# A change to a kernel

A Trainium2 kernel in Tile. Each change is traced through the code before it is run; then its result is given, and at the end why.

## The inputs

From the reference program:

~~~python
D_MODEL = 1024
BATCH = 1
SEQ = 512
DEPTH = 1
MIX_WIDTH = D_MODEL
ATTN_WIDTH = MIX_WIDTH // 2
SSM_WIDTH = MIX_WIDTH - ATTN_WIDTH
HEAD_DIM = 64
N_HEADS = ATTN_WIDTH // HEAD_DIM
DILATED_BRANCHES = ((128, 1), (512, 4), (2048, 16))
BLOCK = 128
SSM_GROUP = 16
N_SSM_GROUPS = SSM_WIDTH // SSM_GROUP
STATE_DIM = 64
D_FF = 2816
IN_WIDTH = 3 * ATTN_WIDTH + SSM_WIDTH
NORM_EPS = 1e-6
DT_MIN = 1e-3
DT_MAX = 1e-1
kernel_name = "hybrid_dilated_alibi_attn_s5_macaron_layer"
_drawn_inputs = setup_inputs
def setup_inputs(seed: int = 0) -> dict:
    key = jax.random.key(seed)
    ks = jax.random.split(key, 24)
    f32 = jnp.float32
    L = DEPTH
    def nrm(k, shape, scale):
        return jax.random.normal(k, shape, f32) * scale
    def gain(k):
        return 1.0 + 0.05 * jax.random.normal(k, (L, D_MODEL), f32)
    n_idx = jnp.arange(STATE_DIM, dtype=f32)
    a_re = -0.5 + 0.01 * jax.random.normal(ks[9], (L, N_SSM_GROUPS, STATE_DIM), f32)
    a_im = math.pi * n_idx + 0.01 * jax.random.normal(ks[10], (L, N_SSM_GROUPS, STATE_DIM), f32)
    log_dt = jax.random.uniform(ks[11], (L, N_SSM_GROUPS), f32,
                                math.log(DT_MIN), math.log(DT_MAX))
    return {
        "x": jax.random.normal(ks[0], (BATCH, SEQ, D_MODEL), f32),
        "ffn1_pre_g": gain(ks[1]),
        "ffn1_w_in": nrm(ks[2], (L, D_MODEL, 2 * D_FF), D_MODEL ** -0.5),
        "ffn1_w_out": nrm(ks[3], (L, D_FF, D_MODEL), D_FF ** -0.5),
        "ffn1_post_g": gain(ks[4]),
        "mix_pre_g": gain(ks[5]),
        "w_mix_in": nrm(ks[6], (L, D_MODEL, IN_WIDTH), D_MODEL ** -0.5),
        "a_re": a_re,
        "a_im": a_im,
        "log_dt": log_dt,
        "b_re": nrm(ks[12], (L, N_SSM_GROUPS, STATE_DIM, SSM_GROUP), (2 * SSM_GROUP) ** -0.5),
        "b_im": nrm(ks[13], (L, N_SSM_GROUPS, STATE_DIM, SSM_GROUP), (2 * SSM_GROUP) ** -0.5),
        "c_re": nrm(ks[14], (L, N_SSM_GROUPS, SSM_GROUP, STATE_DIM), (2 * STATE_DIM) ** -0.5),
        "c_im": nrm(ks[15], (L, N_SSM_GROUPS, SSM_GROUP, STATE_DIM), (2 * STATE_DIM) ** -0.5),
        "d_skip": nrm(ks[16], (L, SSM_WIDTH), 1.0),
        "w_glu": nrm(ks[17], (L, SSM_WIDTH, SSM_WIDTH), SSM_WIDTH ** -0.5),
        "b_glu": nrm(ks[18], (L, SSM_WIDTH), 0.01),
        "w_mix_out": nrm(ks[19], (L, MIX_WIDTH, D_MODEL), MIX_WIDTH ** -0.5),
        "mix_post_g": gain(ks[20]),
        "ffn2_pre_g": gain(ks[21]),
        "ffn2_w_in": nrm(ks[22], (L, D_MODEL, 2 * D_FF), D_MODEL ** -0.5),
        "ffn2_w_out": nrm(ks[23], (L, D_FF, D_MODEL), D_FF ** -0.5),
        "ffn2_post_g": gain(ks[7]),
    }
def setup_inputs(seed=0):
    import zlib
    import numpy as np
    out = dict(_drawn_inputs(seed))
    spreads = {}
    factors = {'a_re': 64.0,
     'b_re': 2.797,
     'b_im': 2.776,
     'c_re': 2.782,
     'c_im': 2.766,
     'b_glu': 23.458,
     'ffn2_post_g': 3.628}
    for name, (base, spread) in spreads.items():
        noise = np.random.default_rng([zlib.crc32(name.encode()), seed]).standard_normal(out[name].shape)
        drawn = base * np.exp(spread * noise) if base else spread * noise
        out[name] = __import__('jax').numpy.asarray(drawn.astype(out[name].dtype))
    for name, factor in factors.items():
        out[name] = (out[name] * factor).astype(out[name].dtype)
    return out
~~~

## The kernel

This version passes the check below. Parts that the changes do not touch are left out, as marked.

~~~python
import math
from contextlib import ExitStack
import concourse.bass as bass
import concourse.tile as tile
from concourse import mybir
from concourse.masks import make_identity
F32 = mybir.dt.float32
F32R = mybir.dt.float32r
I32 = mybir.dt.int32
AF = mybir.ActivationFunctionType
ALU = mybir.AluOpType
AX = mybir.AxisListType
PSUM = bass.MemoryType.PSUM
DRAM = bass.MemoryType.DRAM
P = 128
S = 512
D = 1024
KD = D // P
FF = 2816
NF = FF // P
FMAIN = ((0, 7), (7, 7), (14, 4))
NT = 4
FLAST = ((0, 6), (6, 6), (12, 6))
QOFF = (0, 128, 384, 768, 1280)
RING = 8
HT = S // 2
H = 8
E = 64
NP = 16
T = 4
NCH = S // T
SC = 8
SI = NCH // SC
EPS = 1e-6
BIG = 1e30
class Layer:
    def __init__(self, ctx, tc, a):
        self.tc, self.nc, self.a = tc, tc.nc, a
        pool = lambda n, b, **k: ctx.enter_context(tc.tile_pool(name=n, bufs=b, **k))
        self.cst = pool("cst", 1)
        self.big = pool("big", 6)
        self.wp = pool("wp", 2)
        self.tp = pool("tp", 4)
        self.sp = pool("sp", 2)
        self.ps = pool("ps", 8, space=PSUM)
        self.dr = pool("dr", 1, space=DRAM)
        nc = self.nc
        self.ident = self.cst.tile([P, P], F32, name="ident")
        make_identity(nc, self.ident)
        self.ones = self.cst.tile([P, 2], F32, name="ones")
        nc.vector.memset(self.ones, 1.0)
        self.mhalf = self.cst.tile([P, 4], F32, name="mhalf")
        nc.scalar.activation(out=self.mhalf, in_=self.ones[:, :1].to_broadcast([P, 4]), func=AF.Copy, scale=-0.5)
        self.sm = self.cst.tile([P, 52], F32, name="sm")
        self.gh = self.cst.tile([P, 52], F32, name="gh")
    def g(self, i, k, half=False):
        return (self.gh if half else self.sm)[:, 8 * i + k:8 * i + k + 1]
    def b16(self, name, dt=F32):
        return self.big.tile([P, KD, S], dt, name=name, tag="b16")
    def ktiles(self, name, dt=F32):
        t = self.b16(name, dt)
        f = lambda k: t[:, k]
        f.pair = lambda s: t[:, s]
        return f
    def bank(self, name):
        return self.ps.tile([P, S], F32, name=name, tag="bank")
    def tmp(self, name, dt=F32):
        return self.tp.tile([P, S], dt, name=name, tag="tmp")
    def wtiles(self, n, into=None):
        raw = self.wp.tile([P, 1024], F32, name="wraw", tag="wraw", bufs=3)
        if into is None:
            into = [self.wp.tile([P, 1024], F32R, name=t, tag=t, bufs=4) for t in ("whi", "wlo")]
        return [t[:, :n] for t in (raw, *into)]
    def wsplit(self, raw, hi, lo, pool=False, fix=lambda i: i):
        fix(self.nc.scalar.copy(out=hi, in_=raw))
        eng = self.nc.gpsimd if pool else self.nc.vector
        fix(eng.tensor_tensor(out=lo, in0=raw, in1=hi.bitcast(F32), op=ALU.subtract))
    def load(self, src, shape, into=None, pool=False):
        raw, hi, lo = self.wtiles(shape[0] * shape[1], into)
        self.nc.sync.dma_start(out=raw, in_=src)
        self.wsplit(raw, hi, lo, pool)
        v = lambda t: t.rearrange("p (k m) -> p k m", m=shape[1])
        return v(hi), v(lo)
    def tail_weights(self, pool):
        self.tw = [pool.tile([P, KD * NT * P], F32R, name="tw", tag=f"tw{i}", bufs=1) for i in range(2)]
    def load_tail(self, src, c, pool):
        sl = slice(c * 2 * NT * P, (c + 1) * 2 * NT * P)
        self.load(src[c], (2 * NT, P), [t[:, sl] for t in self.tw], pool)
    def fix(self, i):
        return self.tc.keep_in_program_order(i)
    def dma(self, **k):
        return self.fix(self.nc.sync.dma_start(**k))
    def mm(self, *a, fixed=True, **k):
        i = self.nc.tensor.matmul(*a, **k)
        if fixed:
            self.fix(i)
    def mm3(self, out, lh, ll, rh, rl, first, last, fixed=True):
        self.mm(out, lhsT=lh, rhs=rh, start=first, stop=False, fixed=fixed)
        self.mm(out, lhsT=lh, rhs=rl, start=False, stop=False, fixed=fixed)
        self.mm(out, lhsT=ll, rhs=rh, start=False, stop=last, fixed=fixed)
    def mmk(self, o, w, xh, xl, fixed=True, hooks={}):
        for k in range(KD):
            self.mm3(o, w[0][:, k], w[1][:, k], xh(k), xl(k), k == 0, k == KD - 1, fixed)
            if k in hooks:
                hooks[k]()
    def split(self, hi, lo, src, scale=None, fix=lambda i: i):
        nc = self.nc
        if scale is None:
            nc.scalar.copy(out=hi, in_=src)
            nc.vector.tensor_tensor(out=lo, in0=src, in1=hi.bitcast(F32), op=ALU.subtract)
        else:
            fix(nc.scalar.activation(out=hi, in_=src, func=AF.Copy, scale=scale))
            fix(nc.vector.scalar_tensor_tensor(out=lo, in0=src, scalar=scale, in1=hi.bitcast(F32),
                                               op0=ALU.mult, op1=ALU.subtract))
    def sq_acc(self, acc, src, first, eng=None, fix=lambda i: i):
        nc = self.nc
        t = acc
        if not first:
            t = self.tmp("sq")[:, :src.shape[-1]]
        fix(nc.scalar.activation(out=t, in_=src, func=AF.Square))
        if not first:
            i = (eng or nc.vector).tensor_tensor(out=acc, in0=acc, in1=t, op=ALU.add)
            if eng is nc.gpsimd:
                self.fix(i)
    def fold(self, acc, eng, fix):
        fix(eng.tensor_tensor(out=acc[:, :HT], in0=acc[:, :HT], in1=acc[:, HT:], op=ALU.add))
    def rstd(self, acc, y4, r, h0=0, h1=4, folded=False):
        nc = self.nc
        n = h1 - h0
        y = y4[:, h0:h1]
        def sums(more=(), fix=lambda i: i, fixp=None):
            st = self.bank("st")
            if folded and not more:
                self.fold(acc, nc.gpsimd, fixp or fix)
            t = [acc[:, 0 if folded else h0 * P:], *more]
            for i, ti in enumerate(t):
                for b in range(n):
                    self.mm(st[:, 2 * b:2 * b + 2], lhsT=ti[:, b * P:(b + 1) * P], rhs=self.ones,
                            start=i == 0 and b == 0, stop=i == len(t) - 1 and b == n - 1)
            v = self.sp.tile([P, 4], F32, name="nv", tag="nv")[:, :n]
            fix(nc.vector.tensor_scalar(out=v, in0=st[:, 0:2 * n:2], scalar1=1.0 / D, scalar2=EPS,
                                        op0=ALU.mult, op1=ALU.add))
            (fixp or fix)(nc.gpsimd.tensor_tensor(out=y, in0=v, in1=self.mhalf[:, :n], op=ALU.pow))
        def spread(fix=lambda i: i):
            rp = self.bank("rp")
            for b in range(n):
                self.mm(rp[:, b * P:(b + 1) * P], lhsT=y[:, b:b + 1].to_broadcast([P, P]),
                        rhs=self.ident, start=True, stop=True)
            if r is not None:
                fix(nc.scalar.copy(out=r[:, h0 * P:h1 * P], in_=rp[:, :n * P]))
            return rp[:, :n * P]
        return sums, spread
    def rtiles(self):
        return (self.cst.tile([P, 4], F32, name="r4", tag="r4", bufs=2),
                self.cst.tile([P, S], F32, name="rs", tag="rstd", bufs=2))
    def acct(self):
        return self.cst.tile([P, S], F32, name="acc", tag="acc", bufs=3)
# ... lines 158 to 206 left out
    def boundary(self, y, tail, ipost, half, inext, chunks):
# ... lines 208 to 213 left out
        n4, nr = self.rtiles()
        o = [self.bank("first") for _ in w]
        p4 = self.sp.tile([P, 4], F32, name="p4", tag="p4")
        bank, acc = [None], [self.acct(), self.acct()]
# ... lines 218 to 220 left out
        def product(h, m):
            if m % 2 == 0 or m == 7:
                bank[0] = self.bank("yt").rearrange("p (m t) -> p m t", m=2)
            b = bank[0][:, m % 2 if m < 6 else 0]
            for k in range(NT):
                th, tl = tail(k)
                self.mm3(b, tw[0][:, m, k], tw[1][:, m, k], th[:, hs[h]], tl[:, hs[h]], k == 0, k == NT - 1)
            return bank[0]
        def gather(h, m, n, b, fix=lambda i: i):
            ym = y.pair(slice(m, m + n))[:, :, hs[h]]
            fix(nc.vector.tensor_tensor(out=ym, in0=b[:, :n], in1=ym, op=ALU.add))
        def squares(h, m, n, eng, fix=lambda i: i):
            m2 = slice(m % 2, m % 2 + n)
            t = (acc[h] if m == 0 else self.tmp("sq")).rearrange("p (m t) -> p m t", m=2)[:, m2]
            fix(nc.scalar.activation(out=t, in_=y.pair(slice(m, m + n))[:, :, hs[h]], func=AF.Square))
            if m and eng:
                ac = acc[h].rearrange("p (m t) -> p m t", m=2)[:, m2]
                (fix if eng is V else fx)(eng.tensor_tensor(out=ac, in0=ac, in1=t, op=ALU.add))
            return t.rearrange("p m t -> p (m t)")
        def prep(h, k, fix=lambda i: i):
            t = y(k)[:, hs[h]]
            xk = self.x(k)[:, hs[h]]
            fix(nc.vector.scalar_tensor_tensor(out=t, in0=t, scalar=self.g(ipost, k, half), in1=rr[h],
                                               op0=ALU.mult, op1=ALU.mult))
            fix(nc.vector.tensor_tensor(out=xk, in0=t, in1=xk, op=ALU.add))
            self.split(xh(k)[:, hs[h]], xl(k)[:, hs[h]], xk, self.g(inext, k), fix)
            self.sq_acc(acc2[:, hs[h]], xk, k == 0, nc.gpsimd)
        def begin(h, k, only=None):
            for i in range(len(w)) if only is None else (only,):
                self.mm3(o[i][:, hs[h]], w[i][0][:, k], w[i][1][:, k], xh(k)[:, hs[h]], xl(k)[:, hs[h]],
                         k == 0, k == KD - 1)
        V, G, fx = nc.vector, nc.gpsimd, self.fix
# ... lines 253 to 296 left out
    def ffn_chunks(self, w_in):
        return [w_in[c] for c in (0, NF, 1, NF + 1)]
    def ffn(self, n, first, scope, params):
# ... lines 300 to 304 left out
        o0, _, r, late = first
# ... lines 306 to 311 left out
        step = lambda: next(hook, None)
# ... lines 313 to 317 left out
        def products(f):
            o[f] = []
            for i, c in enumerate((f, NF + f)):
                w = self.ahead.pop(0) if self.ahead else self.load(w_in[c], (KD, P), pool=i == 1)
                b = self.bank("gu")
                self.mmk(b, w, self.xh, self.xl, hooks=between.get((f, i), other[i]))
                o[f].append(b)
        def hidden(f):
            gt, ut = self.tmp("gt"), self.tmp("ut")
            nc.vector.tensor_tensor(out=gt, in0=o[f][0], in1=r, op=ALU.mult)
            nc.scalar.activation(out=gt, in_=gt, func=AF.Silu)
            nc.vector.tensor_tensor(out=ut, in0=o[f][1], in1=r, op=ALU.mult)
            nc.vector.tensor_tensor(out=ut, in0=ut, in1=gt, op=ALU.mult)
            self.split(ah(f % RING), al(f % RING), ut)
        def outp(i):
            f0, nf = FMAIN[i]
            for m in range(KD):
                wh, wl = self.load(w_out[m][:, f0:f0 + nf, :].rearrange("p k m -> p (k m)"), (nf, P), pool=m % 2 == 1)
                b = self.bank("yo")
                for k in range(nf):
                    s = (f0 + k) % RING
                    self.mm3(b, wh[:, k], wl[:, k], ah(s), al(s), k == 0, k == nf - 1)
                if i == 0:
                    nc.scalar.copy(out=y(m), in_=b)
                else:
                    nc.vector.tensor_tensor(out=y(m), in0=b, in1=y(m), op=ALU.add)
# ... lines 344 to 359 left out
        for f in range(NF):
# ... lines 361 to 376 left out
            if f == NF - NT:
# ... lines 378 to 380 left out
                self.tail_weights(scope.enter_context(self.tc.tile_pool(name="bd" + n, bufs=1)))
            if f >= NF - NT:
                self.load_tail(w_tail, f - (NF - NT), f % 2 == 1)
        tail = lambda k: (ah((NF - NT + k) % RING), al((NF - NT + k) % RING))
# ... lines 385 to 388 left out
    def tokens_first(self, scope):
        nc = self.nc
        pool = scope.enter_context(self.tc.tile_pool(name="fin", bufs=1))
        xt = self.ktiles("xt")
        self.xt = lambda b, d: xt(2 * b + d)
        self.gt = pool.tile([P, 2, S], F32, name="gt")
# ... lines 395 to 402 left out
    def finish(self, y, tail):
        nc, V, fx = self.nc, self.nc.vector, self.fix
        tw = [t.rearrange("p (k d c) -> p k d c", k=NT, d=2) for t in self.tw]
        sums = self.sp.tile([P, 4, 2], F32, name="sums", tag="sums")
        rs = self.sp.tile([P, 4], F32, name="rs", tag="rs")
        o, yg = {}, {}
        def product(b, d, k0=0, k1=NT):
            if k0 == 0:
                o[b, d] = self.bank("yt")
            ts = slice(b * P, (b + 1) * P)
            for k in range(k0, k1):
                th, tl = tail(k)
                self.mm3(o[b, d], th[:, ts], tl[:, ts], tw[0][:, k, d], tw[1][:, k, d], k == 0, k == NT - 1)
        def gather(b, d):
            fx(V.tensor_tensor(out=y(b, d), in0=o[b, d], in1=y(b, d), op=ALU.add))
            fx(nc.scalar.activation(out=self.tmp("sq"), in_=y(b, d), func=AF.Square, accum_out=sums[:, b, d:d + 1]))
        def gain(b, d):
            yg[b, d] = self.wp.tile([P, S], F32, name="yg", tag="whi", bufs=4)
            fx(V.tensor_tensor(out=yg[b, d], in0=y(b, d), in1=self.gt[:, d], op=ALU.mult))
        def half_sum(b):
            fx(V.tensor_scalar(out=sums[:, b, :1], in0=sums[:, b, :1], scalar1=4.0 / D, scalar2=4.0 * EPS,
                               op0=ALU.mult, op1=ALU.add))
        def scale(b):
            fx(V.scalar_tensor_tensor(out=sums[:, b, :1], in0=sums[:, b, 1:], scalar=4.0 / D, in1=sums[:, b, :1],
                                      op0=ALU.mult, op1=ALU.add))
            fx(nc.gpsimd.tensor_tensor(out=rs[:, b:b + 1], in0=sums[:, b, :1], in1=self.mhalf[:, :1], op=ALU.pow))
        def final(b, d):
            fx(V.scalar_tensor_tensor(out=yg[b, d], in0=yg[b, d], scalar=rs[:, b:b + 1], in1=self.xt(b, d),
                                      op0=ALU.mult, op1=ALU.add))
            fx((nc.scalar if d else nc.sync).dma_start(
                out=self.a["out"][b * P:(b + 1) * P, d * S:(d + 1) * S], in_=yg[b, d]))
# ... lines 434 to 453 left out
    def ssm_params(self, scope):
        nc, a = self.nc, self.a
        pool, pp = (scope.enter_context(self.tc.tile_pool(name=n, bufs=b)) for n, b in (("prb", 2), ("prm", 1)))
        cnt = [0]
        def new(shape=(NP,), dt=F32, tag=None, bufs=1):
            cnt[0] += 1
            n = tag or f"pp{cnt[0]}"
            return pp.tile([P] + list(shape), dt, name=f"pp{cnt[0]}", tag=n, bufs=bufs)
        V = nc.vector
        tt = lambda o, x, y, op: V.tensor_tensor(out=o, in0=x, in1=y, op=op)
        ts = lambda o, x, s1, s2, o0, o1: V.tensor_scalar(out=o, in0=x, scalar1=s1, scalar2=s2, op0=o0, op1=o1)
        stt = lambda o, x, s, y, o0, o1: V.scalar_tensor_tensor(out=o, in0=x, scalar=s, in1=y, op0=o0, op1=o1)
        MUL, ADD, SUB = ALU.mult, ALU.add, ALU.subtract
        MAGIC = 12582912.0
        ldt, ap, bt, ct = new(), new((2, NP)), new((2, NP, 16)), new((2, NP, 16))
# ... lines 469 to 475 left out
        self.dma(out=ct, in_=a["c_par"])
        def nearest(o, x, scale):
            ts(o, x, scale, MAGIC, MUL, ADD)
            V.tensor_scalar_add(o, o, -MAGIC)
# ... lines 480 to 533 left out
        tt(ab[1][1], e, sn, MUL)
        def cmul(o, x, y, neg_im=False, bc=None):
            shp = [P] + list(o[0].shape[1:])
            t1, t2 = new(shp[1:], tag=f"ct{len(shp)}", bufs=4), new(shp[1:], tag=f"ct{len(shp)}", bufs=4)
# ... lines 538 to 551 left out
        self.pw = self.cst.tile([P, 2, NP, SI], F32, name="pw")
        pw = lambda i: (self.pw[:, 0, :, i], self.pw[:, 1, :, i])
# ... lines 554 to 566 left out
        V.tensor_copy(out=m1[1], in_=ab[1][1])
        den, t0 = new(), new()
# ... lines 569 to 571 left out
        V.reciprocal(out=den, in_=den)
# ... lines 573 to 579 left out
        gb = [pool.tile([P, NP, T, 2, 16], F32, name="gb", tag="b8") for _ in range(2)]
        for q in range(2):
            nc.gpsimd.memset(gb[q], 0.0)
        G = None
        for j in range(T - 1, -1, -1):
            H = tuple(new((NP, 16), tag=f"G{q}", bufs=2) for q in range(2))
            cmul(H, G or (bt[:, 0], bt[:, 1]), ab[1] if G else f, bc=bc16)
            G = H
            yield
            for q in range(2):
                for g in range(2):
                    ps = slice(g * E, (g + 1) * E)
                    nc.scalar.copy(out=gb[q][ps, :, j, g, :], in_=G[q][ps])
            yield
        gbf = [t.rearrange("p n j g c -> p n (j g c)") for t in gb]
        self.w1d = self.dr.tile([P, 2, NP, P], F32, name="w1d")
        self.w2d = self.dr.tile([P, 2, NP, P], F32, name="w2d")
        self.kd = self.dr.tile([32, NP, T, 32], F32, name="kd")
        for q in range(2):
            for n4 in range(0, NP, 4):
                yield
                b = self.bank("w1t")
                for n in range(4):
                    nc.tensor.transpose(b[:, n * P:(n + 1) * P], gbf[q][:, n4 + n], self.ident)
                s = self.tmp("w1s")
                nc.scalar.copy(out=s, in_=b)
                nc.sync.dma_start(out=self.w1d[:, q, n4:n4 + 4].rearrange("p n m -> p (n m)"), in_=s)
        yield
        cz = [new((NP, 2, 16)) for _ in range(2)]
        for q in range(2):
            nc.gpsimd.memset(cz[q], 0.0)
            for g in range(2):
                ps = slice(g * E, (g + 1) * E)
                self.fix(nc.scalar.activation(out=cz[q][ps, :, g, :], in_=ct[ps, q], func=AF.Copy,
                                              scale=1.0 - 2.0 * q))
        czf = [t.rearrange("p n g c -> p n (g c)") for t in cz]
        kt = self.tmp("kt")
        yield
        kb = self.bank("kb")
        for n4 in range(4):
            o = kb[:, n4 * P:(n4 + 1) * P]
            for q in range(2):
                for n in range(4):
                    i = 4 * n4 + n
                    self.mm(o[n * 32:(n + 1) * 32], lhsT=czf[q][:, i], rhs=gbf[q][:, i], start=q == 0, stop=q == 1)
            if n4 == 1:
                yield
        nc.scalar.copy(out=kt, in_=kb)
        yield
        kc = self.bank("kc")
        for n4 in range(4):
            self.fix(nc.tensor.transpose(kc[:, n4 * P:(n4 + 1) * P], kt[:, n4 * P:(n4 + 1) * P], self.ident))
        kf = new((NP, 32))
        self.fix(tt(kf, self.ident[:, 96:P].unsqueeze(1).to_broadcast([P, NP, 32]),
                    dsk.unsqueeze(2).to_broadcast([P, NP, 32]), MUL))
        tt(kf, kc.rearrange("p (n c) -> p n c", c=32), kf, ADD)
        z = [pool.tile([P, NP, T, 2, 16], F32, name="zb", tag="b8") for _ in range(2)]
        for q in range(2):
            nc.gpsimd.memset(z[q], 0.0)
        for d in range(T):
            nc.sync.dma_start(out=self.kd[:, :, d], in_=kf[(T - 1 - d) * 32:(T - d) * 32])
        for t in range(T):
            yield
            w = (new((NP, 16), tag="w2r", bufs=2), new((NP, 16), tag="w2i", bufs=2))
            cmul(w, (ct[:, 0], ct[:, 1]), ab[t + 1], neg_im=True, bc=bc16)
            for q in range(2):
                for g in range(2):
                    ps = slice(g * E, (g + 1) * E)
                    nc.scalar.copy(out=z[q][ps, :, t, g, :], in_=w[q][ps])
        for q in range(2):
            nc.sync.dma_start(out=self.w2d[:, q], in_=z[q].rearrange("p n t g c -> p n (t g c)"))
    def attn_scores(self, ap, hp, qT, kT):
# ... lines 652 to 654 left out
        for _ in range(2):
            b = [self.bank("sc") for _ in range(3)]
            place.append([b[0][:, 384:], b[1][:, :256], b[0][:, :384], b[2]])
        for t in order:
            for i in range(2):
                rows = slice(i * E, i * E + E)
                self.mm(place[i][t], lhsT=qT[rows, t * P:(t + 1) * P], rhs=kT[rows, :(t + 1) * P], start=True, stop=True)
        out = []
        for i in range(2):
            bias = ap.tile([P, S], F32, name="bias", tag="bias", bufs=2)
            nc.sync.dma_start(out=bias, in_=self.a["bias"][2 * hp + i])
            sc = ap.tile([P, 1280], F32, name="sc", tag="sc", bufs=2)
            nm, den, rd = (ap.tile([P, 4], F32, name=n, tag=n, bufs=2) for n in ("nm", "den", "rd"))
            for t in order:
                so = sc[:, QOFF[t]:QOFF[t + 1]]
                nc.vector.tensor_tensor_reduce(out=so, in0=place[i][t], in1=bias[:, 384 - t * P:], scale=1.0,
                                               scalar=3e38, op0=ALU.add, op1=ALU.min, accum_out=nm[:, t:t + 1])
                nc.scalar.activation(out=so, in_=so, func=AF.Exp, bias=nm[:, t:t + 1], scale=-1.0,
                                     accum_out=den[:, t:t + 1])
            nc.vector.reciprocal(out=rd, in_=den)
            for t in range(4):
                so = sc[:, QOFF[t]:QOFF[t + 1]]
                if i == 0:
                    nc.scalar.activation(out=so, in_=so, func=AF.Copy, scale=rd[:, t:t + 1])
                else:
                    nc.vector.tensor_scalar_mul(so, so, rd[:, t:t + 1])
            out.append(sc)
        return out
    def attn_turn(self, ap, sc):
        nc = self.nc
        b = [self.bank("pt") for _ in range(3)]
        pt = ap.tile([P, 1280], F32, name="ptt", tag="ptt", bufs=2)
        place = (0, 512, 1024, 896)
        for kb in (0, 1, 3, 2):
            for t in range(kb, 4):
                i, o = divmod(place[kb] + (t - kb) * P, S)
                c = QOFF[t] + kb * P
                self.fix(nc.tensor.transpose(b[i][:, o:o + P], sc[:, c:c + P], self.ident))
        for i, n in enumerate((512, 512, 256)):
            nc.scalar.copy(out=pt[:, i * S:i * S + n], in_=b[i][:, :n])
        return [pt[:, place[kb]:place[kb] + (4 - kb) * P] for kb in range(4)]
    def attn_values(self, po, pt, vn):
        for kb in range(4):
            for i in range(2):
                self.mm(po[i * E:i * E + E, kb * P:], lhsT=vn[:, kb, i * E:i * E + E], rhs=pt[i][kb],
                        start=kb == 0, stop=kb == 3)
    def mix_chunks(self):
        return [self.a["wmi"][c] for c in range(12, 16)]
    def mix(self, first, scope):
        early = scope.enter_context(ExitStack())
        ap = early.enter_context(self.tc.tile_pool(name="att", bufs=2))
        nc, a, tc = self.nc, self.a, self.tc
        dr = self.dr
        xh, xl = self.xh, self.xl
        o0, r4, r, late = first
        ud = dr.tile([4, P, T, NCH], F32, name="ud")
        def proj(c, hooks={}, w=None):
            w = w or self.load(a["wmi"][c], (KD, P))
            o = self.bank("prj")
            for k in range(KD):
                self.mm3(o, w[0][:, k], w[1][:, k], xh(k), xl(k), k == 0, k == KD - 1)
                if k in hooks:
                    hooks[k]()
                if k == 3 and not hooks:
                    yield
            t = pr[c] = ap.tile([P, S], F32, name="qkvT"[c // 4] + "T", tag="qk", bufs=5)
            if c < 4:
                self.fix(nc.vector.scalar_tensor_tensor(out=t, in0=o, scalar=-0.125, in1=r, op0=ALU.mult, op1=ALU.mult))
            else:
                self.fix(nc.vector.tensor_tensor(out=t, in0=o, in1=r, op=ALU.mult))
            yield
        pr = {}
        um = self.b16("um").rearrange("p (a n) (b c) -> p a (n b) c", a=2, c=P)
        U, M = um[:, 0], um[:, 1]
        self.fix(nc.gpsimd.memset(M, 0.0))
        for j in range(T):
            nc.sync.dma_start(out=M[j * 32:(j + 1) * 32, :, j * 32:],
                              in_=self.kd[:, :, :T - j].rearrange("p n d c -> p n (d c)"))
        for _ in proj(0, {3: late[0], 7: late[1]}):
            pass
        w4 = self.load(a["wmi"][4], (KD, P))
        for m in range(4):
            ut = self.tmp("uT")
            dj = lambda v: v.rearrange("p (c j) -> p j c", j=T)
            nc.vector.tensor_tensor(out=ut.rearrange("p (j c) -> p j c", j=T), in0=dj(o0[m]), in1=dj(r), op=ALU.mult)
            nc.sync.dma_start(out=ud[m].rearrange("p j c -> p (j c)"), in_=ut)
        for j in range(T):
            nc.sync.dma_start(out=U[j * 32:(j + 1) * 32], in_=ud.rearrange("m (n c) j k -> j c (m n) k", c=32)[j])
        w1 = self.b16("w1").rearrange("p (a n) (b c) -> p a (n b) c", a=2, c=P)
        for c in range(2):
            nc.scalar.dma_start(out=w1[:, c], in_=self.w1d[:, c])
        for _ in proj(4, w=w4):
            pass
        def turn_v(hp):
            o = self.bank("vt")
            for b in range(4):
                self.fix(nc.tensor.transpose(o[:, b * P:(b + 1) * P], pr[8 + hp][:, b * P:(b + 1) * P], self.ident))
            vn[hp] = ap.tile([P, 4, P], F32, name="vn", tag="vn", bufs=2)
            nc.scalar.copy(out=vn[hp].rearrange("p b c -> p (b c)"), in_=o)
        Hs = self.b16("Hs").rearrange("p (q n) (b k) -> p q (n b) k", q=2, k=NCH)
        def states(n4):
            for c in range(2):
                b = self.bank("st")
                for n in range(4):
                    self.mm(b[:, n * NCH:(n + 1) * NCH], lhsT=w1[:, c, n4 + n], rhs=U[:, n4 + n], start=True, stop=True)
                nc.scalar.copy(out=Hs[:, c, n4:n4 + 4].rearrange("p n k -> p (n k)"), in_=b)
        def outputs(n4):
            w2 = self.wp.tile([P, 2, 4, P], F32, name="w2", tag="whi", bufs=4)
            nc.sync.dma_start(out=w2, in_=self.w2d[:, :, 4 * n4:4 * n4 + 4])
            b = self.bank("ys")
            for t in range(T):
                ct = slice(t * 32, (t + 1) * 32)
                for q in (None, 0, 1):
                    for n in range(4):
                        i = 4 * n4 + n
                        o = b[n * 32:(n + 1) * 32, t * NCH:(t + 1) * NCH]
                        if q is None:
                            self.mm(o, lhsT=M[:, i, ct], rhs=U[:, i], start=True, stop=False)
                        else:
                            self.mm(o[:, 1:], lhsT=w2[:, q, n, ct], rhs=Hs[:, q, i, :NCH - 1], start=False, stop=q == 1)
            t, z = self.tmp("ge"), zg[:, n4]
            nc.scalar.activation(out=t, in_=b, func=AF.Square)
            nc.vector.scalar_tensor_tensor(out=t, in0=t, scalar=1.0 / 0.044715, in1=b, op0=ALU.add, op1=ALU.mult)
            nc.scalar.activation(out=t, in_=t, func=AF.Tanh, scale=0.044715 * math.sqrt(2.0 / math.pi))
            nc.vector.scalar_tensor_tensor(out=z, in0=t, scalar=1.0, in1=b, op0=ALU.add, op1=ALU.mult)
            self.split(zt[:, n4], zt[:, 4 + n4], z)
        mo = {}
        def out_attn(m, ks=range(4)):
            if m not in mo:
                mo[m] = self.bank("mo"), self.load(a["wmoa"][m], (4, P))
            o, (wh, wl) = mo[m]
            for k in ks:
                self.mm3(o, wh[:, k], wl[:, k], cat[:, k], cat[:, 4 + k], k == 0, k == 3)
            if 3 in ks:
                nc.scalar.copy(out=y(m), in_=o)
        def pieces():
            for c in (1, 5, 8, 2, 6, 9, 3, 7, 10, 11):
                yield from proj(c)
        fill = pieces()
        f = lambda n=1: [next(fill, None) for _ in range(n)]
        vn = {}
        scores = lambda hp: self.attn_scores(ap, hp, pr[hp], pr[4 + hp])
        turn = lambda sc: self.attn_turn(ap, sc)
        def values(hp, pt):
            po = self.bank("pv")
            self.attn_values(po, pt, vn[hp])
            self.split(cat[:, hp], cat[:, 4 + hp], po)
        f()
        sc = scores(0)
        f(3)
        pt = [turn(sc[0])]
        f()
        pt.append(turn(sc[1]))
        sc = scores(1)
        f()
        states(0)
        states(4)
        turn_v(0)
        states(8)
        states(12)
        cat = self.b16("cat", F32R)
        scan = self.scan(ap, Hs)
        def go(n=1):
            for _ in range(n):
                next(scan, None)
        def fg(n=1):
            for _ in range(n):
                f()
                go()
        values(0, pt)
        go(2)
        pt = [turn(sc[0])]
        fg()
        pt.append(turn(sc[1]))
        fg(4)
        for hp in (2, 3):
            sc = scores(hp)
            fg(2)
            turn_v(hp - 1)
            fg()
            values(hp - 1, pt)
            if hp == 2:
                go()
                pt = [turn(sc[0])]
                fg()
                pt.append(turn(sc[1]))
                fg(2)
        go(SC)
        pt = [turn(sc[0]), turn(sc[1])]
        y = self.ktiles("ymix")
        out_attn(0, range(3))
        go(2)
        turn_v(3)
        out_attn(1, range(3))
        go(2)
        values(3, pt)
        out_attn(2, range(3))
        go(100)
        early.close()
        bdm = scope.enter_context(self.tc.tile_pool(name="bdm", bufs=1))
        self.tail_weights(bdm)
        zg = bdm.tile([P, 4, S], F32, name="zg")
        zt = self.b16("zz", F32R)
        tail = lambda c: self.load_tail(a["wmot"], c, True)
        for m in range(3):
            out_attn(m, (3,))
        tail(0)
        for m in range(3, 6):
            out_attn(m)
        tail(1)
        for n4 in range(4):
            outputs(n4)
        st = self.b16("so", F32R)
        so = [st[:, :4], st[:, 4:]]
        def glu(m2):
            wh, wl = self.load(a["wgl"][m2], (8, P), pool=m2 == 0)
            for mm in range(2):
                m = 2 * m2 + mm
                o = self.bank("gl")
                for k in range(4):
                    self.mm3(o, wh[:, 4 * mm + k], wl[:, 4 * mm + k], zt[:, k], zt[:, 4 + k], k == 0, k == 3)
                t = self.tmp("gt")
                nc.scalar.activation(out=t, in_=o, func=AF.Tanh, scale=0.25, bias=self.gh[:, 48 + m:49 + m])
                t2 = self.tmp("go")
                v = lambda w: w.rearrange("p (j c) -> p c j", j=T)
                nc.vector.scalar_tensor_tensor(out=t2.rearrange("p (c j) -> p c j", j=T), in0=v(t), scalar=1.0,
                                               in1=v(zg[:, m]), op0=ALU.add, op1=ALU.mult)
                self.split(so[0][:, m], so[1][:, m], t2, 0.25)
        out_attn(6)
        tail(2)
        glu(0)
        glu(1)
        tail(3)
        out_attn(7)
        return y, lambda i: (so[0][:, i], so[1][:, i])
    def scan(self, ap, Hs):
        tt = lambda o, x, y, op: self.fix(self.nc.vector.tensor_tensor(out=o, in0=x, in1=y, op=op))
        MUL, ADD, SUB = ALU.mult, ALU.add, ALU.subtract
        nb = 4
        h = Hs.rearrange("p q n (s i) -> p q n s i", i=SI)
        pw = self.pw
        def tmp(shape):
            t = ap.tile([P, nb * (SC - 1) * SI], F32, name="sx", tag="scan", bufs=4)
            n = math.prod(shape)
            names = " ".join("abcd"[:len(shape)])
            return t[:, :n].rearrange(f"p ({names}) -> p {names}", **dict(zip("abcd", shape)))
        def step(dst, src, pr, pi, shape):
            full = [2] + shape
            both = lambda v: v.unsqueeze(1).to_broadcast([P] + full)
            t1, t2 = tmp(full), tmp(full)
            tt(t1, both(pr), src, MUL)
            tt(t2, both(pi), src, MUL)
            tt(dst, dst, t1, ADD)
            tt(dst[:, 0], dst[:, 0], t2[:, 1], SUB)
            tt(dst[:, 1], dst[:, 1], t2[:, 0], ADD)
        b1 = lambda v: v.unsqueeze(2).to_broadcast([P, NP, SC])
        for i in range(1, SI):
            step(h[:, :, :, :, i], h[:, :, :, :, i - 1], b1(pw[:, 0, :, 0]), b1(pw[:, 1, :, 0]), [NP, SC])
            yield
        c = ap.tile([P, 2, NP, SC], F32, name="car", tag="car", bufs=1)
        self.fix(self.nc.vector.tensor_copy(out=c, in_=h[:, :, :, :, SI - 1]))
        yield
        for s in range(1, SC):
            step(c[:, :, :, s], c[:, :, :, s - 1], pw[:, 0, :, SI - 1], pw[:, 1, :, SI - 1], [NP])
            yield
        for n in range(0, NP, nb):
            bp = lambda v: v[:, n:n + nb].unsqueeze(2).to_broadcast([P, nb, SC - 1, SI])
            bs = lambda q: c[:, q, n:n + nb, :SC - 1].unsqueeze(3).to_broadcast([P, nb, SC - 1, SI])
            d = h[:, :, n:n + nb, 1:, :]
            for q in range(2):
                t1, t2 = tmp([nb, SC - 1, SI]), tmp([nb, SC - 1, SI])
                tt(t1, bp(pw[:, 0]), bs(q), MUL)
                tt(t2, bp(pw[:, 1]), bs(1 - q), MUL)
                tt(d[:, q], d[:, q], t1, ADD)
                tt(d[:, q], d[:, q], t2, SUB if q == 0 else ADD)
                yield
    def run(self, parts="fmg"):
        a = self.a
        nxt = {"f": (0, self.ffn_chunks(a["w1i"])), "m": (2, self.mix_chunks()), "g": (4, self.ffn_chunks(a["w2i"]))}
        post = {"f": (1, True), "m": (3, False)}
        ipre, chunks = nxt[parts[0]]
        first = self.start(chunks, ipre)
        for p, q in zip(parts, parts[1:] + " "):
            with ExitStack() as scope:
                if p == "m":
                    out = self.mix(first, scope)
                else:
                    out = self.ffn("w1" if p == "f" else "w2", first, scope, p == "f")
                if p != "g":
                    first = self.boundary(*out, *post[p], *nxt[q])
_SHAPES_OUT = (S, D)
def pack(i):
    import numpy as np
    c = np.ascontiguousarray
    mt = lambda w: c(w.reshape(w.shape[0] // P, P, w.shape[1] // P, P).transpose(2, 1, 0, 3))
    gn = lambda v: v.reshape(-1, P).T
    def two(w):
        return c(w[:, :, :-NT]), c(w[:, :, -NT:].reshape(4, 2, P, NT, P).transpose(0, 2, 1, 3, 4)).reshape(4, P, -1)
# ... lines 953 to 955 left out
    o["smalls"] = c(np.concatenate([gn(i[n][0]) for n in (
        "ffn1_pre_g", "ffn1_post_g", "mix_pre_g", "mix_post_g", "ffn2_pre_g", "ffn2_post_g", "b_glu")], 1))
    for n, s in (("w1", "ffn1"), ("w2", "ffn2")):
        o[n + "i"] = mt(i[s + "_w_in"][0]).reshape(2 * NF, P, D)
        o[n + "o"], o[n + "t"] = two(mt(i[s + "_w_out"][0]))
# ... lines 961 to 966 left out
    o["wmi"] = mt(wm).reshape(16, P, D)
    wo, o["wmot"] = two(mt(i["w_mix_out"][0]))
    o["wmoa"] = wo.reshape(KD, P, 4 * P)
    o["wgl"] = c(mt(i["w_glu"][0]).reshape(2, 2, P, 4 * P).transpose(0, 2, 1, 3)).reshape(2, P, 8 * P)
    st = lambda v: v.reshape(NP, 2, E, *v.shape[2:]).swapaxes(0, 1)
    gp = lambda v: np.moveaxis(st(v), 2, 1).reshape(P, NP, *v.shape[2:])
    d = np.arange(P)[:, None] + 384 - np.arange(S)
    n = (d <= 128) + (d % 4 == 0).astype(int) + (d % 16 == 0)
    n = np.where(d >= 0, n, 0)
    nlog = np.where(n > 0, -np.log(np.maximum(n, 1)), BIG)
    o["bias"] = c(np.stack([2.0 ** -(h + 1) * d + nlog for h in range(H)]).astype(np.float32))
    o["log_dt"] = c(i["log_dt"][0].reshape(NP, 2).T)
    o["d_skip"] = c(i["d_skip"][0].reshape(NP, 32).T)
    pair = lambda x, y: c(np.stack([x, y], 1))
    o["a_par"] = pair(gp(i["a_re"][0]), gp(i["a_im"][0]))
# ... lines 982 to 985 left out
def kernel(**inputs):
    import numpy as np
    import concourse.bacc as bacc
    from concourse.bass_utils import run_bass_kernel_spmd
    nc = bacc.Bacc("TRN2", target_bir_lowering=False, num_devices=1)
    arrays = pack(inputs)
    aps = {n: nc.dram_tensor(n, v.shape, mybir.dt.from_np(v.dtype), kind="ExternalInput").ap()
           for n, v in arrays.items()}
    aps["out"] = nc.dram_tensor("out", _SHAPES_OUT, F32, kind="ExternalOutput").ap()
# ... lines 995 to 1000 left out
~~~

## The check

Each version is built for the chip and then run in the instruction-level simulator with its race detector on. The run must end, and the outputs must be finite and agree with the reference within bounds. A version can fail by a data race, a semaphore race, a deadlock, NaN or inf, wrong values, a read of memory that it has not written, or a refusal by the build. The simulator fills memory that was never written with NaN and refuses most reads of bytes that still belong to an earlier tile. Tile gives a tile its slot at its first write; tiles of one tag take their slots in the order in which the code first writes them, while other ready work may be reordered; a deadlock over slots is found when the kernel is built.

## Change 1, to the kernel above

~~~diff
--- before.py
+++ after.py
@@ -51,6 +51,8 @@
         nc.vector.memset(self.ones, 1.0)
         self.mhalf = self.cst.tile([P, 4], F32, name="mhalf")
         nc.scalar.activation(out=self.mhalf, in_=self.ones[:, :1].to_broadcast([P, 4]), func=AF.Copy, scale=-0.5)
+        self.mone = self.cst.tile([P, 4], F32, name="mone")
+        nc.vector.memset(self.mone, -1.0)
         self.sm = self.cst.tile([P, 52], F32, name="sm")
         self.gh = self.cst.tile([P, 52], F32, name="gh")
     def g(self, i, k, half=False):
@@ -671,13 +673,16 @@
                                                scalar=3e38, op0=ALU.add, op1=ALU.min, accum_out=nm[:, t:t + 1])
                 nc.scalar.activation(out=so, in_=so, func=AF.Exp, bias=nm[:, t:t + 1], scale=-1.0,
                                      accum_out=den[:, t:t + 1])
-            nc.vector.reciprocal(out=rd, in_=den)
+            if hp < 2:
+                nc.vector.reciprocal(out=rd, in_=den)
+            else:
+                nc.gpsimd.tensor_tensor(out=rd, in0=den, in1=self.mone, op=ALU.pow)
             for t in range(4):
                 so = sc[:, QOFF[t]:QOFF[t + 1]]
-                if i == 0:
+                if hp < 2:
+                    nc.vector.tensor_scalar_mul(so, so, rd[:, t:t + 1])
+                else:
                     nc.scalar.activation(out=so, in_=so, func=AF.Copy, scale=rd[:, t:t + 1])
-                else:
-                    nc.vector.tensor_scalar_mul(so, so, rd[:, t:t + 1])
             out.append(sc)
         return out
     def attn_turn(self, ap, sc):
@@ -735,8 +740,9 @@
         w4 = self.load(a["wmi"][4], (KD, P))
         for m in range(4):
             ut = self.tmp("uT")
-            dj = lambda v: v.rearrange("p (c j) -> p j c", j=T)
-            nc.vector.tensor_tensor(out=ut.rearrange("p (j c) -> p j c", j=T), in0=dj(o0[m]), in1=dj(r), op=ALU.mult)
+            nc.vector.tensor_tensor(out=ut.rearrange("p (j i s) -> p s i j", j=T, s=SC),
+                                    in0=o0[m].rearrange("p (s i j) -> p s i j", j=T, s=SC),
+                                    in1=r.rearrange("p (s i j) -> p s i j", j=T, s=SC), op=ALU.mult)
             nc.sync.dma_start(out=ud[m].rearrange("p j c -> p (j c)"), in_=ut)
         for j in range(T):
             nc.sync.dma_start(out=U[j * 32:(j + 1) * 32], in_=ud.rearrange("m (n c) j k -> j c (m n) k", c=32)[j])
@@ -752,14 +758,17 @@
             vn[hp] = ap.tile([P, 4, P], F32, name="vn", tag="vn", bufs=2)
             nc.scalar.copy(out=vn[hp].rearrange("p b c -> p (b c)"), in_=o)
         Hs = self.b16("Hs").rearrange("p (q n) (b k) -> p q (n b) k", q=2, k=NCH)
+        ends = ap.tile([P, 2, NP, SC], F32, name="ends", tag="ends", bufs=1)
         def states(n4):
             for c in range(2):
                 b = self.bank("st")
                 for n in range(4):
                     self.mm(b[:, n * NCH:(n + 1) * NCH], lhsT=w1[:, c, n4 + n], rhs=U[:, n4 + n], start=True, stop=True)
-                nc.scalar.copy(out=Hs[:, c, n4:n4 + 4].rearrange("p n k -> p (n k)"), in_=b)
+                b = b.rearrange("p (n k) -> p n k", k=NCH)
+                nc.scalar.copy(out=Hs[:, c, n4:n4 + 4, SC:], in_=b[:, :, :NCH - SC])
+                nc.scalar.copy(out=ends[:, c, n4:n4 + 4], in_=b[:, :, NCH - SC:])
         def outputs(n4):
-            w2 = self.wp.tile([P, 2, 4, P], F32, name="w2", tag="whi", bufs=4)
+            w2 = bdm.tile([P, 2, 4, P], F32, name="w2", tag="w2", bufs=2)
             nc.sync.dma_start(out=w2, in_=self.w2d[:, :, 4 * n4:4 * n4 + 4])
             b = self.bank("ys")
             for t in range(T):
@@ -771,13 +780,14 @@
                         if q is None:
                             self.mm(o, lhsT=M[:, i, ct], rhs=U[:, i], start=True, stop=False)
                         else:
-                            self.mm(o[:, 1:], lhsT=w2[:, q, n, ct], rhs=Hs[:, q, i, :NCH - 1], start=False, stop=q == 1)
+                            self.mm(o, lhsT=w2[:, q, n, ct], rhs=Hs[:, q, i], start=False, stop=q == 1)
             t, z = self.tmp("ge"), zg[:, n4]
             nc.scalar.activation(out=t, in_=b, func=AF.Square)
             nc.vector.scalar_tensor_tensor(out=t, in0=t, scalar=1.0 / 0.044715, in1=b, op0=ALU.add, op1=ALU.mult)
             nc.scalar.activation(out=t, in_=t, func=AF.Tanh, scale=0.044715 * math.sqrt(2.0 / math.pi))
             nc.vector.scalar_tensor_tensor(out=z, in0=t, scalar=1.0, in1=b, op0=ALU.add, op1=ALU.mult)
             self.split(zt[:, n4], zt[:, 4 + n4], z)
+            nc.scalar.mul(z, z, 0.25)
         mo = {}
         def out_attn(m, ks=range(4)):
             if m not in mo:
@@ -805,15 +815,15 @@
         pt = [turn(sc[0])]
         f()
         pt.append(turn(sc[1]))
+        f()
         sc = scores(1)
-        f()
         states(0)
         states(4)
         turn_v(0)
         states(8)
         states(12)
         cat = self.b16("cat", F32R)
-        scan = self.scan(ap, Hs)
+        scan = self.scan(ap, Hs, ends)
         def go(n=1):
             for _ in range(n):
                 next(scan, None)
@@ -826,10 +836,10 @@
         pt = [turn(sc[0])]
         fg()
         pt.append(turn(sc[1]))
-        fg(4)
+        fg(5)
         for hp in (2, 3):
             sc = scores(hp)
-            fg(2)
+            fg()
             turn_v(hp - 1)
             fg()
             values(hp - 1, pt)
@@ -838,63 +848,69 @@
                 pt = [turn(sc[0])]
                 fg()
                 pt.append(turn(sc[1]))
-                fg(2)
-        go(SC)
+                fg(3)
+        go(7)
         pt = [turn(sc[0]), turn(sc[1])]
         y = self.ktiles("ymix")
         out_attn(0, range(3))
-        go(2)
+        go()
         turn_v(3)
         out_attn(1, range(3))
-        go(2)
         values(3, pt)
+        go()
         out_attn(2, range(3))
-        go(100)
         early.close()
         bdm = scope.enter_context(self.tc.tile_pool(name="bdm", bufs=1))
         self.tail_weights(bdm)
         zg = bdm.tile([P, 4, S], F32, name="zg")
         zt = self.b16("zz", F32R)
-        tail = lambda c: self.load_tail(a["wmot"], c, True)
+        tail = lambda c: self.load_tail(a["wmot"], c, False)
         for m in range(3):
             out_attn(m, (3,))
-        tail(0)
-        for m in range(3, 6):
-            out_attn(m)
-        tail(1)
+        go()
+        out_attn(3)
         for n4 in range(4):
             outputs(n4)
+            if n4 < 3:
+                if n4 == 0:
+                    go()
+                out_attn(4 + n4)
+                tail(n4)
         st = self.b16("so", F32R)
         so = [st[:, :4], st[:, 4:]]
-        def glu(m2):
-            wh, wl = self.load(a["wgl"][m2], (8, P), pool=m2 == 0)
-            for mm in range(2):
-                m = 2 * m2 + mm
-                o = self.bank("gl")
-                for k in range(4):
-                    self.mm3(o, wh[:, 4 * mm + k], wl[:, 4 * mm + k], zt[:, k], zt[:, 4 + k], k == 0, k == 3)
+        wg = [[v[:, 4 * m:4 * m + 4] for v in w] for w in (self.load(a["wgl"][m2], (8, P)) for m2 in range(2))
+              for m in range(2)]
+        og = {}
+        def glu(m, ks=range(4)):
+            if m not in og:
+                og[m] = self.bank("gl")
+            for k in ks:
+                self.mm3(og[m], wg[m][0][:, k], wg[m][1][:, k], zt[:, k], zt[:, 4 + k], k == 0, k == 3)
+            if 3 in ks:
                 t = self.tmp("gt")
-                nc.scalar.activation(out=t, in_=o, func=AF.Tanh, scale=0.25, bias=self.gh[:, 48 + m:49 + m])
+                nc.scalar.activation(out=t, in_=og[m], func=AF.Tanh, scale=0.25, bias=self.gh[:, 48 + m:49 + m])
                 t2 = self.tmp("go")
-                v = lambda w: w.rearrange("p (j c) -> p c j", j=T)
-                nc.vector.scalar_tensor_tensor(out=t2.rearrange("p (c j) -> p c j", j=T), in0=v(t), scalar=1.0,
-                                               in1=v(zg[:, m]), op0=ALU.add, op1=ALU.mult)
-                self.split(so[0][:, m], so[1][:, m], t2, 0.25)
-        out_attn(6)
-        tail(2)
-        glu(0)
-        glu(1)
+                nc.vector.scalar_tensor_tensor(out=t2, in0=t, scalar=1.0, in1=zg[:, m], op0=ALU.add, op1=ALU.mult)
+                v = lambda w: w.rearrange("p (s i j) -> p j i s", j=T, s=SC)
+                self.split(v(so[0][:, m]), v(so[1][:, m]), t2.rearrange("p (j i s) -> p j i s", j=T, s=SC))
+        for m in range(2):
+            glu(m, range(3))
+        for m in range(2):
+            glu(m, (3,))
+        glu(2)
         tail(3)
+        glu(3)
         out_attn(7)
         return y, lambda i: (so[0][:, i], so[1][:, i])
-    def scan(self, ap, Hs):
-        tt = lambda o, x, y, op: self.fix(self.nc.vector.tensor_tensor(out=o, in0=x, in1=y, op=op))
+    def scan(self, ap, Hs, ends):
+        V = self.nc.vector
+        tt = lambda o, x, y, op: self.fix(V.tensor_tensor(out=o, in0=x, in1=y, op=op))
         MUL, ADD, SUB = ALU.mult, ALU.add, ALU.subtract
         nb = 4
-        h = Hs.rearrange("p q n (s i) -> p q n s i", i=SI)
+        h = Hs.rearrange("p q n (i s) -> p q n i s", s=SC)
         pw = self.pw
         def tmp(shape):
-            t = ap.tile([P, nb * (SC - 1) * SI], F32, name="sx", tag="scan", bufs=4)
+            t = ap.tile([P, 2 * nb * (SI - 1) * SC], F32, name="sx", tag="scan", bufs=2)
             n = math.prod(shape)
             names = " ".join("abcd"[:len(shape)])
             return t[:, :n].rearrange(f"p ({names}) -> p {names}", **dict(zip("abcd", shape)))
@@ -909,25 +925,29 @@
             tt(dst[:, 1], dst[:, 1], t2[:, 0], ADD)
         b1 = lambda v: v.unsqueeze(2).to_broadcast([P, NP, SC])
         for i in range(1, SI):
-            step(h[:, :, :, :, i], h[:, :, :, :, i - 1], b1(pw[:, 0, :, 0]), b1(pw[:, 1, :, 0]), [NP, SC])
+            step(ends if i == SI - 1 else h[:, :, :, i + 1], h[:, :, :, i], b1(pw[:, 0, :, 0]), b1(pw[:, 1, :, 0]),
+                 [NP, SC])
             yield
-        c = ap.tile([P, 2, NP, SC], F32, name="car", tag="car", bufs=1)
-        self.fix(self.nc.vector.tensor_copy(out=c, in_=h[:, :, :, :, SI - 1]))
+        self.fix(V.memset(h[:, :, :, 0, :1], 0.0))
+        self.fix(V.tensor_copy(out=h[:, :, :, 0, 1:], in_=ends[:, :, :, :SC - 1]))
         yield
-        for s in range(1, SC):
-            step(c[:, :, :, s], c[:, :, :, s - 1], pw[:, 0, :, SI - 1], pw[:, 1, :, SI - 1], [NP])
+        for s in range(2, SC):
+            step(h[:, :, :, 0, s], h[:, :, :, 0, s - 1], pw[:, 0, :, SI - 1], pw[:, 1, :, SI - 1], [NP])
             yield
         for n in range(0, NP, nb):
-            bp = lambda v: v[:, n:n + nb].unsqueeze(2).to_broadcast([P, nb, SC - 1, SI])
-            bs = lambda q: c[:, q, n:n + nb, :SC - 1].unsqueeze(3).to_broadcast([P, nb, SC - 1, SI])
-            d = h[:, :, n:n + nb, 1:, :]
+            nn = slice(n, n + nb)
+            shape = [nb, SI - 1, SC]
+            c = h[:, :, nn, 0]
+            bp = lambda q: pw[:, q, nn, :SI - 1].unsqueeze(3).to_broadcast([P] + shape)
+            bc = lambda q: c[:, q].unsqueeze(2).to_broadcast([P] + shape)
+            d = h[:, :, nn, 1:]
             for q in range(2):
-                t1, t2 = tmp([nb, SC - 1, SI]), tmp([nb, SC - 1, SI])
-                tt(t1, bp(pw[:, 0]), bs(q), MUL)
-                tt(t2, bp(pw[:, 1]), bs(1 - q), MUL)
+                t1, t2 = tmp(shape), tmp(shape)
+                tt(t1, bp(0), bc(q), MUL)
+                tt(t2, bp(1), bc(1 - q), MUL)
                 tt(d[:, q], d[:, q], t1, ADD)
                 tt(d[:, q], d[:, q], t2, SUB if q == 0 else ADD)
-                yield
+            yield
     def run(self, parts="fmg"):
         a = self.a
         nxt = {"f": (0, self.ffn_chunks(a["w1i"])), "m": (2, self.mix_chunks()), "g": (4, self.ffn_chunks(a["w2i"]))}
~~~

### Trace

1. The diff, hunk by hunk.
 - Constructor: new `mone` [P, 4] in `cst`, filled by a vector memset.
 - `attn_scores`: for hp >= 2, `rd` comes from a gpsimd `pow`; the scaling of `sc` changes engine by hp.
 - `ut`: columns go from (j, s, i) to (j, i, s).
 - `states`: writes `Hs` shifted by SC columns, and the last SC columns into new `ends` (pool `ap`, bufs=1).
 - `outputs`: `w2` moves from tag `whi` of `wp` to `bdm`, tag `w2`, bufs=2; the matmul covers all 128 columns; `z` is scaled by 0.25 at the end.
 - Driver: the f/fg/go counts move, two `go()` come after `early.close()`, and out_attn/tail/glu are reordered, with `wg` loaded in full.
 - `scan`: new layout, `car` removed, tag `scan` has bigger tiles and bufs=2.

2. `mone`: written by `nc.vector.memset(self.mone, -1.0)` before any use. The pow has `den`, `mone` and `rd` all [P, 4] in SBUF, with no PSUM operand, so gpsimd may take it; `rstd` uses the same op with `mhalf`. `den` is a sum of exponentials, positive, so the -1 power is finite. Closed.

3. Token order. A token is s*64 + i*4 + j, with 8*16*4 = 512. `"p (s i j) -> p s i j"` on `o0[m]` and `r`, and `"p (j i s) -> p s i j"` on `ut`, all give [P, 8, 16, 4]. Three free dims match what the scan's tensor_tensor operands already have. U's column becomes k' = i*8 + s. M acts column by column, so it does not care. Closed.

4. `states`: does every column of `Hs` get written? `Hs[:, c, n4:n4 + 4, SC:]` is [P, 4, 120] from columns 0..119; `ends` gets columns 120..127, [P, 4, 8]. Columns 0..7 are left to the scan: `V.memset(h[:, :, :, 0, :1], 0.0)` writes s=0 and the copy from `ends[:, :, :, :SC - 1]` writes s=1..7. Position i then holds the state entering chunk i.

5. Scan arithmetic. Trip i=1: h[2] += a*h[1]. Middle, i=8: h[9] += a*h[8]. Last, i=15: ends += a*h[15]. Then h[0, 1] = ends[0], and for s=2..7 h[0, s] += a^16 * h[0, s-1], using the same `SI - 1` power as before. Finally h[i] += pw[i-1]*h[0] for i=1..15, with shape [4, 15, 8] = 480 elements <= 960. The full-width matmul in `outputs` adds zero for the first chunk. The values agree with the old scheme.

6. Does the scan touch `ap` after it closes? Yields: 15 + 1 + 6 + 4 = 26. Nexts: go(2) 2, fg 3, fg(5) 8; hp=2: 9, 10, go 11, 12, fg(3) 15; hp=3: 16, 17; go(7) 24, go 25, go 26. The 26th runs the last block, before `early.close()`. The two later `go()` only meet the end of the generator, so no tile is taken from the closed pool.

7. Projections: 10 pieces, two yields each. `f` calls: 1, 4, 5, 6, then 7, 12, 13, 14, 15, 18, 19, 20. pr[8] is ready at 6, before turn_v(0); pr[2] and pr[6] at 10, before scores(2) at 12; pr[9] at 12, before turn_v(1) at 13; pr[3] and pr[7] at 16, before scores(3) at 18; pr[10] at 18; pr[11] at 20. Each reader follows its writer, and `scores` now starts with no `prj` bank open, so at most 6 banks come on top of finished ones.

8. Slots. Tag `scan`, bufs=2: t1 and t2 are written and used on the vector queue in fixed order, and the next t1 waits only on an earlier instruction of that queue. Tag `b16`, 6 slots: x, um, Hs, cat, y, zz are live; `so` waits for um or Hs, whose last readers in `outputs(3)` are emitted earlier. Tag `whi`: out_attn(0..2) hold 3 of 4; later wg0, wg1 and out_attn(7) need 3. No cycle.

9. `glu`: `split(zt...)` reads unscaled z, then `nc.scalar.mul(z, z, 0.25)` scales it; t2 = (t+1)*z/4 and the split drops its 0.25. The product is the same, and `v` puts (j, i, s) back to token order. `wg` index 2*m2+m picks rows 4*m..4*m+3 as before. Closed.

10. Space: does `bdm` still fit? Bytes per partition for the pools that stay open:
 - `big`: 6 * 16384 = 98304.
 - `wp`: wraw 3*4096 + whi 4*4096 + wlo 4*4096 = 45056.
 - `tp`: 4 * 2048 = 8192.
 - `cst`: acc 6144, rstd 4096, pw 2048, ident 512, together 12800; the small ones (ones, mhalf, mone, sm, gh, r4) 608 at 32-byte granularity.
 - `sp`: nv, p4, sums, rs at 2*32 each, 256.
 The sum is 165216, before anything in the left-out lines.

11. On top of it, in turn (`early.close()` frees `ap` before `bdm` opens):
 - Old `ap`: qk 10240 + bias 4096 + sc 10240 + nm/den/rd 192 + ptt 10240 + vn 4096 + scan 7168 + car 1024 = 47296; with `mone` not yet there, 165184 + 47296 = 212480.
 - Old `bdm`: tw 2*16384 + zg 8192 = 40960, total 206144.
 - New `ap`: scan 7680, ends 1024 for car: 47808, total 213024.
 - New `bdm`: tw 32768 + zg 8192 + w2 2*4096 = 49152, total 214368.
 The Trainium skill's SBUF page gives 224 KiB less 16 KiB of descriptor scratch, about 208 KiB, which is 212992. The old maximum sits 512 below that; the new `bdm` total sits 1376 above.

12. Does rounding rescue it? Only the large tiles: 98304 + 45056 + 8192 + 12800 + 49152 = 213504, still 512 above 212992. The `ap` overrun of 32 bytes depends on padding; the `bdm` overrun does not. Leaving tag `whi` gives nothing back, since `whi` keeps bufs=4 for the weights. All of these tags are used, and `pw`, `acc` and `rstd` belong to pools open for the whole kernel.

13. Weighing. Data flow, scan, counts, slots and operands close. The left-out lines can only add to the space total. What stays uncertain is whether the builder's limit is exactly 212992; the old kernel's fit 512 bytes below it agrees. The fault that would be met first is the build finding no space for `bdm` with the new `w2` buffers, on every schedule. Forecast: refused by the build for space; should the limit be looser, the version is expected to pass.

Verdict before the run: the build refuses it (chance of passing: 36 in 100).

### Result

The version was refused by the build.

~~~text
ValueError: Not enough space for pool "att" with 46.6875 kb per partition, max_allocated=0 in MemoryType.SB. There was 46.5 kb per partition left
  Pool allocated at kernel.py:710
  line 1016, in kernel: with ExitStack() as ctx:
~~~

## Trying a fix

Step 11 names it: its new `ap`, 47808 bytes, is the message's 46.6875 kb; the 46.5 kb left is 47616, so 192 are missing. Its `bdm`, 49152, exceeds that room too. Scan scratch needs 480 elements, not 960; one `w2` buffer brings `bdm` to 45056.

~~~diff
--- before.py
+++ after.py
@@ -769,5 +769,5 @@
                 nc.scalar.copy(out=ends[:, c, n4:n4 + 4], in_=b[:, :, NCH - SC:])
         def outputs(n4):
-            w2 = bdm.tile([P, 2, 4, P], F32, name="w2", tag="w2", bufs=2)
+            w2 = bdm.tile([P, 2, 4, P], F32, name="w2", tag="w2", bufs=1)
             nc.sync.dma_start(out=w2, in_=self.w2d[:, :, 4 * n4:4 * n4 + 4])
             b = self.bank("ys")
@@ -911,5 +911,5 @@
         pw = self.pw
         def tmp(shape):
-            t = ap.tile([P, 2 * nb * (SI - 1) * SC], F32, name="sx", tag="scan", bufs=2)
+            t = ap.tile([P, nb * (SI - 1) * SC], F32, name="sx", tag="scan", bufs=2)
             n = math.prod(shape)
             names = " ".join("abcd"[:len(shape)])
~~~

`att` falls by 3840 bytes to 43968 and `bdm` to 45056, both below 47616. The scan's largest views are 256 and 480 elements, so they fit. With one `w2` slot, each load waits for the matmuls of the preceding `outputs`, which come earlier in fixed order, so no cycle arises. The remaining risk is a fault behind the refusal, such as slots elsewhere or the rearranged `split` outputs; a pass is likely. Chance of passing: 83 in 100.

The patched version passed the check.

The run confirms that the two hunks together satisfy the build and the rest of the check. Neither hunk was tested alone, so the `bdm` excess stays arithmetic, and the patched version was not run on a chip. The patch cures the fault for the check. It gives up the second `w2` buffer: a load of `w2` can no longer overlap the matmuls of the preceding `outputs`. The scan's layout and arithmetic stay as changed.

## Why change 1 failed

The rule, which comes from the message, is that a pool must fit in the space left when it is allocated.

Before the change the scan's temporaries were four of 448 floats, 7168 bytes, and the whole of `att` was 47296, inside the room. The change made them two of 960 floats, 7680 bytes, while `ends` replaced `car` at the same 1024.

On a chip. The build refuses this version, so no program exists and nothing reaches a chip.

The trace in hindsight. The forecast was right, but its leading cause was wrong. Step 11 decided it and counted `att` exactly, "47808"; step 13 then put first "no space for `bdm`", whereas `att` is opened earlier and was refused.

Step 11 "sits 512 below": with `mone` at 32 bytes, the old `att` had 47648 - 47296 = 352 bytes spare. Step 11 "1376 above": 49152 - 47616 = 1536. Step 12 "`ap` overrun of 32 bytes": 192.

Step 7's "`scores` now starts with no `prj` bank open" does not hold for `scores(0)`: it follows a single `f()`, which leaves `proj(1)` at its first yield with its `prj` bank open. This had no part in the refusal.

Step 10's sum, 165216, and the 47616 left make 212832, about 208 KiB. The result settles that `att` does not fit and agrees with a limit of about 208 KiB. The `bdm` overrun is real by arithmetic, not run; the patched version lacks it.

To carry over. When a change resizes temporaries or moves tiles between pools in a nearly full SBUF, add up in bytes each pool that is open together, tile size times `bufs`, and judge first the pool that is opened first.
